# A change to a kernel

A Trainium2 kernel in raw Bass. Each change is traced through the code before it is run; then its result is given, and at the end why.

## The inputs

From the reference program:

~~~python
D_MODEL = 1024
BATCH = 1
SEQ = 512
DEPTH = 2
PLE_DIM = 256
N_EVEN = (DEPTH + 1) // 2
N_ODD = DEPTH // 2
RG_WIDTH = 512
RG_BLOCKS = 8
RG_BLOCK = RG_WIDTH // RG_BLOCKS
RG_CONV = 4
RG_C = 8.0
ML_HEADS = 4
ML_HEAD_DIM = 128
ML_WIDTH = ML_HEADS * ML_HEAD_DIM
ML_CONV = 4
ML_CHUNK = 64
HY_IN = 2 * RG_WIDTH + 4 * ML_WIDTH + 2 * ML_HEADS
HY_MIX = RG_WIDTH + ML_WIDTH
AT_HEADS = 16
AT_KV_HEADS = 4
AT_HEAD_DIM = 64
WINDOW = 128
ROPE_THETA = 10000.0
AT_QKV = (AT_HEADS + 2 * AT_KV_HEADS) * AT_HEAD_DIM
FF_DIM = 3 * D_MODEL
FF_CONV = 3
EPS = 1e-6
N_MIXERS = 4
MACARON_W = 0.5
D_FF = 2816
ROPE_BASE = 10000.0
REL_BUCKETS = 32
REL_MAX_DIST = 128
MLA_HEADS = 16
MLA_Q_RANK = 384
MLA_KV_RANK = 256
MLA_NOPE = 64
MLA_ROPE = 32
MLA_V = 64
MLA_Q_BLOCK = 128
RWKV_HEAD = 64
RWKV_HEADS = D_MODEL // RWKV_HEAD
RWKV_DECAY_LORA = 64
RWKV_A_LORA = 64
RWKV_GATE_LORA = 160
RWKV_GN_EPS = 64e-5
MOBA_HEADS = 16
MOBA_HEAD_DIM = D_MODEL // MOBA_HEADS
MOBA_BLOCK = 256
def setup_inputs(seed=0):
    out = dict(first_inputs(seed))
    for name, value in second_inputs(seed + 1).items():
        if name != "x":
            out[name + "_2"] = value
    return out
def setup_inputs(seed=0):
    import zlib
    import numpy as np
    out = dict(_drawn_inputs(seed))
    spreads = {}
    factors = {'norm_ple': 4.528,
     'rg_b_a': 8.0,
     'rg_b_x': 8.0,
     'ml_conv_b': 6.232,
     'at_q_norm': 8.0,
     'at_k_norm': 8.0,
     'at_sinks': 4.555,
     'ff_conv_b': 3.777,
     'mla_q_norm_2': 8.0,
     'mla_kv_norm_2': 4.984,
     'rwkv_wd1_2': 5.166,
     'rwkv_wd2_2': 4.75,
     'rwkv_a0_2': 4.839,
     'rwkv_gn_w_2': 12.382,
     'rwkv_gn_b_2': 29.003,
     'rwkv_k_k_2': 2.773,
     'rwkv_r_k_2': 3.326}
    for name, (base, spread) in spreads.items():
        noise = np.random.default_rng([zlib.crc32(name.encode()), seed]).standard_normal(out[name].shape)
        drawn = base * np.exp(spread * noise) if base else spread * noise
        out[name] = jnp.asarray(drawn.astype(out[name].dtype))
    for name, factor in factors.items():
        out[name] = (out[name] * factor).astype(out[name].dtype)
    return out
~~~

## The kernel

This version passes the check below. Parts that the changes do not touch are left out, as marked.

~~~python
from contextlib import ExitStack
import numpy as np
import concourse.bass as bass
from concourse import mybir
F32 = mybir.dt.float32
I32 = mybir.dt.int32
ALU = mybir.AluOpType
ACT = mybir.ActivationFunctionType
AX = mybir.AxisListType.X
P = 128
T = 512
NB = T // P
DB = 1024 // P
RING = 3
TILE = 16
# ... lines 16 to 20 left out
LORA_G = 160
DECAY = float(np.exp(-0.5))
STAGES = []
def stage(name, products, smalls, blocks):
    STAGES.append((name, products, smalls, blocks))
# ... lines 26 to 53 left out
stage("mla", 0, 0, 0)
stage("mla_out", DB, 0, DB * DB)
second_ffn(8)
# ... lines 57 to 64 stand in the diff
def starts():
    at, m, s, w = {}, 0, 0, 0
    for name, products, smalls, blocks in STAGES:
        at[name] = (m, s, w)
# ... lines 69 to 71 left out
AT = starts()
# ... lines 73 to 78 left out
PARTS_TAKEN = ("P6", "P7", "P5", "P4", "P3")
HY_PARTS = {"conv": (0, 96), "gates": (160, 8), "v": (168, 32), "o": (128, 32), "g": (96, 32)}
HY_PRODUCTS = {"conv": 0, "gates": 12, "v": 14, "o": 18, "g": 22}
# ... lines 82 to 87 stand in the diff
def stream():
    tiles, place, skipped, plain = [], {}, 0, None
    for name, _, _, blocks in STAGES:
        w, n = AT[name][2], int("".join(c for c in name if c.isdigit()) or -1)
        if name == f"up{n}" and n in QUARTERED:
            for p in range(QUARTERED[n]):
                of = []
# ... lines 95 to 101 left out
            plain = None
        elif name == f"down{n}" and n in DOWNS:
# ... lines 104 to 108 left out
            plain = None
        else:
            order = range(blocks)
            if name == "hy_in":
# ... lines 113 to 119 stand in the diff
                place[w + b] = (len(tiles) - 1, plain)
                at, of = w + b + skipped, tiles[-1][1]
# ... lines 122 to 131 stand in the diff
    return tiles, place
STREAM, PLACE = stream()
TILE_OF = {what: n for n, (what, _) in enumerate(STREAM) if what}
QUARTER_TILES = {what: g for g, what in enumerate(TILE_OF)}
# ... lines 136 to 145 stand in the diff
    return sum(len(pieces(t)) for t in range(n % RING, n + 1, RING))
def plain_tiles(n):
    return sum(what is None for what, _ in STREAM[:n + 1])
def part_order():
    part, taken, copied = {}, {}, {}
    for n, ff in QUARTERED.items():
        up, down, tiles = f"up{n}", f"down{n}", len(chunks(ff))
# ... lines 153 to 195 left out
VAT, NV = {}, 0
for _name, _n in VECTORS.items():
# ... lines 198 to 205 stand in the diff
    NC += _n
def constants():
# ... lines 208 to 216 left out
    turn = np.zeros((P, P))
    for j in range(64, 96):
        turn[j + 16 if j < 80 else j - 16, j] = -1.0 if j < 80 else 1.0
# ... lines 220 to 229 stand in the diff
    c["sel"] = sel.reshape(P, 512)
    k = np.arange(2 * P)
# ... lines 232 to 240 stand in the diff
        def sb(name, *shape):
            return ctx.enter_context(nc.sbuf_tensor(name, [P, *shape], F32))
        names = {}
        def S(name):
            if name not in names:
                names[name] = ctx.enter_context(nc.semaphore(name))
            return names[name]
        X = sb("residual", DB, T)
        H = sb("normed", DB, T)
        A = sb("area_a", 24, T)
        B = sb("area_b", 24, T)
        ring = sb("weight_ring", RING, TILE * P)
        TM = sb("temporary", 4, T)
        SQ = sb("squares", 2, T)
        RB = sb("rstd", T)
        PT = sb("per_layer_input", 2, T)
        D = sb("area_d", 10, T)
# ... lines 258 to 263 stand in the diff
        SC = D[:, 5:8, :].rearrange("p a t -> p (a t)")
        SA = D[:, 8:10, :]
        bank = [ctx.enter_context(nc.psum_tensor(f"bank{b}", [P, T], F32)) for b in range(8)]
        def vec(name, j):
            return V[:, VAT[name] + j, :]
        def const(name, j=0, n=P):
            return C[:, CAT[name] + j * n:CAT[name] + (j + 1) * n]
        product_full, small_full = S("product_full"), S("small_full")
        product_done = [S(f"product_done{b}") for b in range(4)]
        small_done = [S(f"small_done{b}") for b in range(4)]
        def pbank(m):
            return bank[m % 4]
        def sbank(s):
            return bank[4 + s % 4]
        def full(eng, m):
            eng.wait_ge(product_full, m + 1)
        def done(eng, m):
            eng.wait_ge(product_done[m % 4], m // 4 + 1)
        def sfull(eng, s):
            eng.wait_ge(small_full, s + 1)
        def sdone(eng, s):
            eng.wait_ge(small_done[s % 4], s // 4 + 1)
# ... lines 286 to 358 left out
        def hy_in(what, j=0):
            return AT["hy_in"][0] + HY_PRODUCTS[what] + j
        HY_SMALL = {}
        for what, heads in (("rg", range(8)), ("columns", (0,)), ("rows", range(8)), ("scores", (0, 1)), ("sums", (0,)),
                            ("scores", (2,)), ("sums", (1,)), ("square", (0,)), ("scores", (3,)), ("sums", (2,)),
                            ("square", (1,)), ("sums", (3,)), ("square", (2, 3))):
# ... lines 365 to 367 left out
        def hy_small(what, hd=0, part=0):
# ... lines 369 to 378 left out
        def at_columns(what, w):
            o = 16 * ("max", "sum", "sink", "one").index(what) + 4 * (w % 4)
            return SM[:, o:o + 4]
        def at_scores(v):
            return AT["at"][0] + v
# ... lines 384 to 393 stand in the diff
        MLAG = 3
        def mla_scores(u):
# ... lines 396 to 405 left out
        STEPS = [(c, g) for c in range(NB) for g in range(4)]
        HEAD = 64
        low_scratch = nc.dram_tensor("low_scratch", (P, 64 * P), F32).ap()
        inverse_scratch = nc.dram_tensor("inverse_scratch", (2, 2, P, 1024), F32).ap()
        def rw_in(what, j=0):
            return AT["rw_in"][0] + RW_PRODUCTS[what] + (2 * j if what in ("w2", "a2") else j)
        def rw_in_small(what, j):
            return AT["rw_in"][1] + {"spread": 0, "low": 8, "bonus": 40}[what] + j
        def mixed_with(what, k):
            place = ("k", "w1", "a1", "g", "v", "r").index(what)
            return 2 * DB + 2 * k + place - 1 if what in ("a1", "g") else DB * place + k + 1
        KEY_SUMS, KEY_NORM = bank[4][:, 0:64], D[:, 9, 416:480]
        def chunk(c):
            return slice(c * P, (c + 1) * P)
        def by_head(x):
            return x.rearrange("p (e t) -> p e t", t=P)
# ... lines 422 to 433 left out
        LOW32 = D[:, 2, :]
# ... lines 435 to 440 left out
        TOK = [flat[:, 768 * q:768 * q + 768].rearrange("p (b t) -> p b t", t=P) for q in range(2)]
        Z = D[:, 5, 256:512].rearrange("p (z v) -> p z v", v=HEAD)
        U = D[:, 9, 256:512].rearrange("p (e v) -> p e v", v=HEAD)
        START = [D[:, 0, 256 * q:256 * q + 256].rearrange("p (b t) -> p b t", t=P) for q in range(2)]
        STATE = RB[:, :].rearrange("p (j v) -> p j v", v=HEAD)
# ... lines 446 to 458 stand in the diff
            for k in range(DB):
                sp.dma_start(X[:, k, :], X_T[k * P:(k + 1) * P, :]).then_inc(S(f"x_landed{k}"), 16)
            sp.dma_start(C[:, :], io["constants"]).then_inc(S("constants_landed"), 16)
            tiles = io["weights"]
            rw_tile = PLACE[AT["rw_in"][2] + RW_PARTS["k"][0]][0]
            def store_low(g):
                for c in range(NB):
# ... lines 466 to 468 left out
                    sp.dma_start(low_scratch[:, n * T:(n + 1) * T], staging(n)).then_inc(S(f"low_stored{n % 2}"), 16)
# ... lines 470 to 484 left out
            def load_step(i):
# ... lines 486 to 493 left out
                for n, into in ((0, D32), (1, D32T)):
                    for b in range(4):
# ... lines 496 to 498 left out
                        sp.dma_start(by_head(into[i % 2])[rows, :, rows], source).then_inc(S(f"step_landed{i % 2}"), 16)
                n = NB * g + c
                sp.dma_start(LOW_T[i % 2], low_scratch[:, n * T:(n + 1) * T]).then_inc(S(f"step_landed{i % 2}"), 16)
            for n, (_, _) in enumerate(STREAM):
# ... lines 503 to 516 left out
                if n >= RING:
                    before = STREAM[n - RING][0]
                    if before is None:
# ... lines 520 to 528 stand in the diff
                sp.wait_ge(S("result_ready"), k + 1)
                sp.dma_start(io["out"][k * P:(k + 1) * P, :], H[:, k, :]).then_inc(S("result_stored"), 16)
            sp.wait_ge(S("result_stored"), 16 * DB)
        @block.gpsimd
        def _(po):
# ... lines 534 to 539 left out
            po.dma_start(PT[:, :, :], io["p"][0]).then_inc(S("p0_landed"), 16)
            for h in range(4):
                for j in range(NB):
                    po.wait_ge(S("ml_exp"), 4 * h + j + 1)
                    w = B[:, 12 + 4 * (h % 2) + j, j * P:(j + 1) * P]
                    po.tensor_tensor(w, w, const("upto"), ALU.mult).then_inc(S("ml_masked"), 1)
# ... lines 546 to 570 left out
            po.dma_start(PT[:, :, :], io["p"][1]).then_inc(S("p1_landed"), 16)
# ... lines 572 to 595 left out
            def invert(h, steps):
# ... lines 597 to 606 left out
                for j in range(31):
                    below, upto = 31 - j, j + 1
                    part = rank_one[:, 0:below * upto].rearrange("p (t s) -> p t s", s=upto)
# ... lines 610 to 612 left out
                    po.tensor_tensor(part, column, row, ALU.mult).then_inc(S("inverse_step"), 1)
# ... lines 614 to 620 left out
            by_token = KEY_NORM.rearrange("p (t h) -> p t h", h=16)
            po.wait_ge(S("key_rstd"), 1)
            for j in range(DB):
                if j >= 2:
                    sfull(po, rw_in_small("spread", j - 2))
# ... lines 626 to 639 stand in the diff
        def _(pe):
            at = {"m": 0, "s": 0, "w": 0, "free_inc": 0, "open": 0}
            def mm(out, lhsT, rhs, start, stop, inc=None):
                i = pe.matmul(out, lhsT, rhs, start=start, stop=stop)
                if inc is not None:
                    i.then_inc(inc, 1)
                elif at["free_inc"]:
                    i.then_inc(tile_used, at["free_inc"])
                    at["free_inc"] = 0
            def weight(n=1):
                w = at["w"]
                tile, b = PLACE[w]
                assert PLACE[w + n - 1] == (tile, b + n - 1)
                if b == 0:
                    at["free_inc"], at["open"] = at["free_inc"] + at["open"], 1
                    tile_landed(pe, tile)
                at["w"] = w + n
                return ring[:, tile % RING, b * P:(b + n) * P]
            def product():
                m = at["m"]
                at["m"] += 1
                if m >= 4:
                    pe.wait_ge(product_done[m % 4], m // 4)
                return m
            def small():
                s = at["s"]
                at["s"] += 1
                if s >= 4:
                    pe.wait_ge(small_done[s % 4], s // 4)
                return s
            def begin(name):
# ... lines 671 to 677 stand in the diff
                    pe.wait_ge(small_done[3], at["s"] // 4)
                if n in (3, 6):
                    fill(norm_bank, T, T)
# ... lines 681 to 709 left out
            def token_major(rhs_of, kb, cols, ready):
                ms = []
# ... lines 712 to 742 left out
            def part(out, left, right, ni, begins, ends, ready=None):
# ... lines 744 to 747 left out
            def quarter(what, name, p, ni, i0, source, sums, begins, ends, ready=None):
# ... lines 749 to 860 left out
            def square_sum(hd):
                s = small()
                pe.wait_ge(S("ml_square"), hd + 1)
                mm(sbank(s)[:, :], const("ones"), SQ[:, hd % 2, :], True, True, small_full)
# ... lines 865 to 909 left out
            def square_sum(j):
                s = small()
                pe.wait_ge(S("at_square"), j + 1)
                mm(sbank(s)[:, :], const("halves"), SQ[:, j % 2, :], True, True, small_full)
# ... lines 914 to 1082 left out
            def spread(j):
                s = small()
                pe.wait_ge(S("key_widened"), j + 1)
                for t in range(NB):
                    mm(sbank(s)[:, t * P:(t + 1) * P], SQ[:, j % 2, t * P:(t + 1) * P],
                       const("ident"), True, True, small_full if t == NB - 1 else None)
# ... lines 1089 to 1130 left out
            for j in range(8):
                ms = [product(), product()]
# ... lines 1133 to 1167 left out
            def low64(i):
# ... lines 1169 to 1180 left out
            def to_z(i):
                c, g = STEPS[i]
                ms = [product(), product()]
# ... lines 1184 to 1188 left out
            def to_y(i):
                c, g = STEPS[i]
                ms = [product(), product()]
# ... lines 1192 to 1194 left out
                for n, left in enumerate((B, A)):
                    for b in range(2):
                        for half in range(2):
                            rows, j, o = slice(64 * half, 64 * half + 64), 2 * g + b, (2 * n + b) * P
                            mm(pbank(ms[half])[:, o:o + P], left[rows, 8 + j, chunk(c)], A[rows, j, chunk(c)], True, True,
                               product_full if n and b else None)
            def token_values(i):
# ... lines 1202 to 1209 stand in the diff
                for n, x in enumerate((B, A)):
                    for b in range(2):
                        q = 2 * n + b
                        t = pe.transpose(pbank(m)[:, q * P:(q + 1) * P], x[:, 8 + 2 * g + b, chunk(c)], const("ident"))
                t.then_inc(product_full, 1)
# ... lines 1215 to 1256 left out
            def state(i):
                tok = TOK[i % 2]
                s = small()
                done(pe, RW_PRODUCT["keys", i])
                halves = slice(0, 64), slice(64, P)
                for b in range(2):
                    for half, rows in enumerate(halves):
                        mm(sbank(s)[rows, 64 * b:64 * b + 64], tok[:, b, rows], U[:, 2 * half + b, :], True, False)
# ... lines 1265 to 1270 stand in the diff
            to_y(0)
            low64(0)
# ... lines 1273 to 1275 left out
            for i in range(16):
# ... lines 1277 to 1283 left out
                u(i)
                if more:
# ... lines 1286 to 1335 stand in the diff
                        (lambda k: done(pe, gn_gate(k))) if j == 0 else settled)
            norm_sum(11)
# ... lines 1338 to 1342 left out
        def _(act):
            count = {"n": 0}
            def a(out, in_, func, **kw):
                return act.activation(out, in_, func, **kw)
            def own(i):
                count["n"] += 1
                i.then_inc(S("scalar_step"), 1)
                act.wait_ge(S("scalar_step"), count["n"])
            def took(i, m):
                i.then_inc(product_done[m % 4], 1)
            def stook(i, s):
                i.then_inc(small_done[s % 4], 1)
            def square(n, i):
# ... lines 1356 to 1364 left out
                a(SQ[:, i % 2, :], X[:, k, :], ACT.Square).then_inc(S("square_ready"), 1)
            def norm(n, first=0):
# ... lines 1367 to 1373 left out
                a(ROOT, norm_bank[:, 0:NB], ACT.Sqrt, scale=1 / 1024, bias=vec("eps", 0)).then_inc(S("norm_root"), 1)
                for k in range(1, DB if 6 <= n < 12 else 0):
                    act.wait_ge(S("normed_scaled"), (DB - 1) * (n - 6) + k)
                    a(H[:, k, :], H[:, k, :], ACT.Identity, bias=MODS[:, 24 * (n - 6) + k, :]).then_inc(S("normed_ready"), 1)
            def ada_load(g):
# ... lines 1379 to 1382 left out
                act.dma_start(w[:, 0:k * P], io["weights"][b // TILE][:, b % TILE * P:]).then_inc(ada_landed[g % 2], 16)
                act.dma_start(w[:, k * P:24 * P], io["weights"][b // TILE + 1][:, 0:(24 - k) * P])\
                    .then_inc(ada_landed[g % 2], 16)
            def up_gelu(n, layer):
# ... lines 1387 to 1392 left out
                for p in range(FF1):
# ... lines 1394 to 1396 left out
                    a(copy_of("p1", p), part_bank("P1"), ACT.Identity).then_inc(part_copied, 1)
# ... lines 1398 to 1563 left out
            def up_silu(n):
# ... lines 1565 to 1574 left out
                tiles = len(chunks(ff))
                for q in range(DB // 2):
# ... lines 1577 to 1579 left out
                    a(copy_of("p1", q), part_bank("P1"), ACT.Identity).then_inc(part_copied, 1)
# ... lines 1581 to 1590 left out
            for j in range(5):
# ... lines 1592 to 1596 left out
                a(SQ[:, j % 2, :], B[:, 16 + j, :], ACT.Square).then_inc(S("mla_square"), 1)
# ... lines 1598 to 1608 left out
            scale = float(96 ** -0.5)
            for w in range(8 * NB + MLAG - 1):
                for half in range(2):
                    if w < 8 * NB:
# ... lines 1613 to 1616 left out
                        a(mla_probs(u), mla_scores(u)[:, 0:(n + 1) * P], ACT.Exp, scale=scale,
                          bias=mla_columns("max", w)[:, half:half + 1],
                          accum_out=mla_columns("sum", w)[:, half:half + 1]).then_inc(S("mla_exp"), 1)
# ... lines 1620 to 1632 left out
            for j in range(DB + 1):
# ... lines 1634 to 1637 left out
                if j >= 1:
# ... lines 1639 to 1641 left out
                    a(SQ[:, (j - 1) % 2, :], B[:, j - 1, :], ACT.Square).then_inc(S("kk_square"), 1)
# ... lines 1643 to 1647 left out
            a(KEY_NORM, KEY_NORM, ACT.Sqrt).then_inc(S("key_root"), 1)
            for j, (out, rows) in enumerate(((PT[:, 0, :], P), (PT[0:32, 1, :], 32))):
# ... lines 1650 to 1655 stand in the diff
                    full(act, m)
                    took(a(B[:, first + j, :], pbank(m)[:, :], ACT.Sigmoid, bias=vec(name, j)), m)
# ... lines 1658 to 1689 left out
            def start(i):
                act.wait_ge(S("rw_carried"), i - 3)
# ... lines 1692 to 1695 left out
                        .then_inc(S("rw_start"), 1)
            def token_major_copies(i):
# ... lines 1698 to 1712 stand in the diff
            for i, (c, g) in enumerate(STEPS):
                s = RW_SMALL["z", i]
                sfull(act, s)
                stook(a(Z, sbank(s)[:, 0:256].rearrange("p (z v) -> p z v", v=HEAD), ACT.Identity), s)
                if i + 1 < 16:
# ... lines 1718 to 1737 stand in the diff
        @block.vector
        def _(dve):
# ... lines 1740 to 1742 left out
            ts, tt, stt = dve.tensor_scalar, dve.tensor_tensor, dve.scalar_tensor_tensor
            def own(i):
                count["n"] += 1
                i.then_inc(S("vector_step"), 1)
                dve.wait_ge(S("vector_step"), count["n"])
            def took(i, m):
                i.then_inc(product_done[m % 4], 1)
            def stook(i, s):
                i.then_inc(small_done[s % 4], 1)
            def norm(n, gain, shift=None, out=None, between=None):
                dve.wait_ge(S("norm_root"), n + 1)
                dve.reciprocal(RSTD, ROOT).then_inc(S("rstd_ready"), 1)
# ... lines 1755 to 1766 left out
            def add_square(n, i):
                if 1 <= i < 6:
# ... lines 1769 to 1771 left out
                    tt(RB[:, :], SQ[:, 0, :] if i == 1 else RB[:, :], SQ[:, i % 2, :], ALU.add).then_inc(S("squares_added"), 1)
# ... lines 1773 to 1792 left out
            def ada_half(layer, h):
# ... lines 1794 to 1799 left out
                for k in range(4 * (h % 2), 4 * (h % 2) + 4):
                    part, c = w[:, k:24:DB, :], SM[:, 80 + k:81 + k]
# ... lines 1802 to 1813 left out
                def gated(p):
                    dve.wait_ge(S("gelu_ready"), done_taps + p + 1)
                    tt(A[:, p, :], GATE, upper_of(p), ALU.mult).then_inc(part_taken, 1)
# ... lines 1817 to 1970 left out
            def gated(hd):
                sdone(dve, hy_small("sums", hd, 0))
                sdone(dve, hy_small("square", hd))
                own(dve.reciprocal(TM[:, 1, :], TM[:, 1, :]))
                own(stt(TM[:, 2, :], A[:, hd, :], vec("ml_norm", hd), TM[:, 1, :], ALU.mult, ALU.mult))
                done(dve, hy_in("o", hd))
                tt(B[:, hd, :], TM[:, 2, :], A[:, 8 + hd, :], ALU.mult).then_inc(S("y_ml"), 1)
# ... lines 1978 to 2104 left out
                def gated(p):
                    part_is_copied(dve, name, p, "act")
                    part_is_taken(dve, name, p, "P3")
                    tt(A[:, p, :], GATE, UPPER, ALU.mult).then_inc(part_taken, 1)
                    if p % 2:
                        part_is_taken(dve, name, p, "MUL")
                        hidden_sum(ff, p // 2)
# ... lines 2112 to 2182 left out
            for j0, n, name in ((0, 3, "mla_q_norm"), (3, 2, "mla_kv_norm")):
# ... lines 2184 to 2186 left out
                for j in range(n):
                    b = B[:, 16 + j0 + j, :]
                    stt(b, b, vec(name, j), t, ALU.mult, ALU.mult).then_inc(S("mla_normed"), 1)
# ... lines 2190 to 2196 left out
            tt(kr, kr, TM[64:96, 2, :], ALU.add).then_inc(S("mla_key"), 1)
# ... lines 2198 to 2213 left out
            scale = float(96 ** -0.5)
            for w in range(8 * NB + MLAG + 1):
                if w < 8 * NB:
                    n, most = w % NB, mla_columns("max", w)
                    for half in range(2):
                        u = 2 * w + half
# ... lines 2220 to 2226 stand in the diff
                if 1 <= w <= 8 * NB:
                    dve.wait_ge(S("mla_exp"), 2 * w)
                    dve.reciprocal(mla_columns("one", w - 1), mla_columns("sum", w - 1)).then_inc(S("mla_one_over"), 1)
# ... lines 2230 to 2253 left out
            for j in range(DB):
                done(dve, rw_in("k", j))
                ts(B[:, j, :], A[:, 8 + j, :], vec("rwkv_k_k", j), None, ALU.mult).then_inc(S("kk_raw"), 1)
# ... lines 2257 to 2265 left out
            dve.reciprocal(KEY_NORM, KEY_NORM).then_inc(S("key_rstd"), 1)
# ... lines 2267 to 2285 left out
            def scaled(j):
# ... lines 2287 to 2292 left out
                tt(B[:, 8 + j, :], B[:, 8 + j, :], TM[:, j % 2, :], ALU.mult).then_inc(S("rw_scaled"), 1)
# ... lines 2294 to 2302 left out
            dve.memset(TM[:, :, :], 0.0).then_inc(S("blocks_cleared"), 1)
# ... lines 2304 to 2308 left out
            def bonus(j):
# ... lines 2310 to 2324 left out
            def each(m):
                return m.unsqueeze(1).to_broadcast([P, 4, P])
# ... lines 2327 to 2333 stand in the diff
                stook(tt(D64, by_head(D32[i % 2])[0:64, :, 0:64], sbank(s)[0:64, 0:256].rearrange("p (e t) -> p e t", t=64),
                         ALU.add), s)
# ... lines 2336 to 2354 left out
            def carry(i):
                c, g = STEPS[i]
                sdone(dve, RW_SMALL["state", i - 4])
# ... lines 2358 to 2363 stand in the diff
            to_y(0)
            inverse64(0)
            for i, (c, g) in enumerate(STEPS):
# ... lines 2367 to 2377 left out
                s = RW_SMALL["u", i]
                sfull(dve, s)
# ... lines 2380 to 2413 stand in the diff
            add_quartered("down11", 5)
            norm(12, lambda k: vec("final_g", k), out=S("result_ready"))
# ... lines 2416 to 2423 left out
def _gate_up(w, half):
    order = np.arange(2 * half).reshape(2, half // P, P).transpose(1, 0, 2).reshape(-1)
    return _blocks(w[:, order])
def _weights(i):
    hy, at = i["hy_w_in"][0], i["at_w_qkv"][0]
# ... lines 2429 to 2432 left out
        own = np.concatenate([_gate_up(i["ff_w_up"][l], 3072), _blocks(i["ff_w_down"][l])]).reshape(24, 24, P, P)
# ... lines 2434 to 2466 left out
def _vectors(i):
    def cols(a):
        return np.asarray(a, np.float32).reshape(-1, P).T
    b = i["hy_b_in"][0]
    gates = np.zeros((P, 2), np.float32)
# ... lines 2472 to 2486 left out
    half = np.float32(10000.0) ** (-np.arange(32, dtype=np.float32) * np.float32(2.0 / 64))
# ... lines 2488 to 2492 left out
    return np.concatenate([v[n] for n in VECTORS], axis=1)[:, :, None].astype(np.float32, copy=False)
# ... lines 2494 to 2501 left out
def kernel(**inputs):
# ... lines 2503 to 2523 left out
    for name, a in arrays.items():
        dt = I32 if name == "positions" else F32
        io[name] = nc.dram_tensor(f"in_{name}_dram", a.shape, dt, kind="ExternalInput").ap()
    io["out"] = nc.dram_tensor("out_dram", (1024, T), F32, kind="ExternalOutput").ap()
# ... lines 2528 to 2530 left out
~~~

## The check

Each version is built for the chip and then run in the instruction-level simulator with its race detector on. The run must end, and the outputs must be finite and agree with the reference within bounds. A version can fail by a data race, a semaphore race, a deadlock, NaN or inf, wrong values, a read of memory that it has not written, or a refusal by the build. The simulator fills memory that was never written with NaN and refuses most reads of bytes that still belong to an earlier tile.

## Change 1, to the kernel above

~~~diff
--- before.py
+++ after.py
@@ -57,8 +57,8 @@
 second_ffn(9)
 stage("norm10", 0, 0, 0)
 stage("rw_in", 24 + 2 + 16 + 2, 8 + 32 + 8, 24 * DB + 2 * DB + 16 + 2 * DB)
-stage("rw", 7 * 16, 8 * 16, 0)
-stage("rw_g", 8 + 1, 16, 16)
+stage("rw", 7 * 16 - 4, 8 * 16 - 4 + 15, 0)
+stage("rw_g", 8, 1 + 8, 16)
 stage("rw_out", DB, 0, DB * DB)
 second_ffn(11)
 stage("norm12", 0, 0, 0)
@@ -82,6 +82,7 @@
 RW_PARTS = {"k": (64, 64), "w1": (192, 8), "a1": (200, 8), "g": (208, 16), "w2": (224, 8), "a2": (232, 8),
             "v": (128, 64), "r": (0, 64)}
 RW_PRODUCTS = {"k": 0, "w1": 8, "a1": 9, "g": 10, "w2": 12, "a2": 13, "v": 28, "r": 36}
+GATE_BLOCKS = [8 * h + b for h in range(2) for b in (0, 2, 4, 6, 1, 3, 5, 7)]
 LOW_BESIDE = {2: 0, 3: 1, 4: 2, 5: 3}
 def chunks(ff):
     return [(k, min(8, ff - k)) for k in range(0, ff, 8)]
@@ -113,7 +114,14 @@
                 order = [b for first, n_blocks in HY_PARTS.values() for b in range(first, first + n_blocks)]
             if name == "rw_in":
                 order = [b for first, n_blocks in RW_PARTS.values() for b in range(first, first + n_blocks)]
+            if name == "rw_g":
+                order = GATE_BLOCKS
             for b in order:
+                quarter = b % 8 // 2 if name == "rw_g" and b % 2 else None
+                if quarter:
+                    place[w + b] = (len(tiles) - 1, plain - 1)
+                    tiles[-1][1].append((plain - 1, 1, w + b + skipped, quarter))
+                    continue
                 if plain is None or plain == TILE:
                     tiles.append((None, []))
                     plain = 0
@@ -122,10 +130,11 @@
                 if name in ("down1", "down4"):
                     i = b + 2 * FF1 * DB
                     at = AT[f"up{n}"][2] + skipped + 48 * (i // 24) + i % 24
-                if of and of[-1][2] + of[-1][1] == at and not (name == "rw_in" and b == RW_PARTS["a2"][0]):
+                if quarter is None and of and len(of[-1]) == 3 and of[-1][2] + of[-1][1] == at \
+                        and not (name == "rw_in" and b == RW_PARTS["a2"][0]):
                     of[-1] = (of[-1][0], of[-1][1] + 1, of[-1][2])
                 else:
-                    of.append((plain, 1, at))
+                    of.append((plain, 1, at) if quarter is None else (plain, 1, at, quarter))
                 plain += 1
             if name in ("down1", "down4"):
                 skipped += FFN_BLOCKS
@@ -136,10 +145,10 @@
 QUARTER_NAMES = list(TILE_OF)
 def pieces(n):
     out = []
-    for a, length, w in STREAM[n][1]:
+    for a, length, w, *quarter in STREAM[n][1]:
         while length:
             k = min(length, TILE - w % TILE)
-            out.append((a, k, w // TILE, w % TILE))
+            out.append((a, k, w // TILE, w % TILE, *quarter))
             a, length, w = a + k, length - k, w + k
     return out
 def landings(n):
@@ -198,8 +207,7 @@
     VAT[_name] = NV
     NV += _n
 CONSTS = {"ident": 128, "ones": 128, "halves": 128, "turn": 128, "turn_mla": 128, "upto": 128,
-          "before_t": 128, "before": 128, "level": 7 * 128, "level0_t": 128, "sel": 512,
-          "band": 256, "causal": 512, "pick": 4 * NB}
+          "before_t": 128, "level5": 128, "centre": 128, "heads": 64, "of_heads": 256, "sel": 512, "band": 256, "causal": 128, "pick": 4 * NB}
 CAT, NC = {}, 0
 for _name, _n in CONSTS.items():
     CAT[_name] = NC
@@ -220,10 +228,14 @@
     c["turn_mla"] = turn
     c["upto"] = (i[:, None] <= i[None, :]) * 1.0
     c["before_t"] = (i[:, None] < i[None, :]) * 1.0
-    c["before"] = (i[:, None] > i[None, :]) * 1.0
-    c["level"] = np.concatenate([((i[:, None] >> n) % 2 == 1) * ((i[None, :] >> n) == (i[:, None] >> n) - 1)
-                                 for n in range(7)], axis=1) * 1.0
-    c["level0_t"] = c["level"][:, :P].T
+    c["level5"] = ((i[:, None] >> 5) % 2 == 1) * ((i[None, :] >> 5) == (i[:, None] >> 5) - 1) * 1.0
+    c["centre"] = c["ident"] - c["halves"] / 64
+    heads, of_heads = np.zeros((P, 2, 32)), np.zeros((P, 2, P))
+    for q in range(2):
+        for e in range(2):
+            heads[64 * e:64 * e + 64, q, 2 * q + e] = 1.0
+            of_heads[2 * q + e::32, q, 64 * e:64 * e + 64] = 1.0
+    c["heads"], c["of_heads"] = heads.reshape(P, 64), of_heads.reshape(P, 256)
     sel = np.zeros((P, 4, P))
     for h in range(4):
         sel[h, h, :] = 1.0
@@ -232,9 +244,7 @@
     band = (k[None, :] > i[:, None]) & (k[None, :] <= i[:, None] + P)
     c["band"] = np.where(band, 0.0, -1e30)
     c["pick"] = np.broadcast_to(np.eye(NB).reshape(1, 4 * NB), (P, 4 * NB))
-    causal = np.zeros((P, 512))
-    causal[:, 384:] = np.where(i[None, :] <= i[:, None], 0.0, -1e30)
-    c["causal"] = causal
+    c["causal"] = np.where(i[None, :] <= i[:, None], 0.0, -1e30)
     return np.concatenate([c[n] for n in CONSTS], axis=1).astype(np.float32)
 def build(nc, io):
     with ExitStack() as ctx:
@@ -258,6 +268,8 @@
         RW = D[:, 0:5, :]
         V = sb("vector_columns", NV, 1)
         C = sb("constant_matrices", NC)
+        SQY = sb("step_squares", 2, P)
+        GV = sb("group_variances", T)
         MODS = sb("modulations", 144, 1)
         GS = sb("modulated_gains", 48, 1)
         SM = sb("small_columns", 96)
@@ -384,10 +396,9 @@
         def at_small(what, v):
             return AT["at"][1] + AT_ORDER[what, v]
         def gn_small(what, j):
-            return AT["rw_g"][1] + {"mean": 0, "spread": 8}[what] + j
+            return AT["rw_g"][1] + {"sum": 0, "spread": 1}[what] + j
         def gn_gate(j):
-            return AT["rw_g"][0] + j + (j >= 2)
-        GN_SUMS, GN_RSTD = AT["rw_g"][0] + 2, D[:, 9, 416:480]
+            return AT["rw_g"][0] + j
         def at_in_small(what, b):
             s = AT["at_in"][1]
             return s + ((2 * b - 1 if b else 0) if what == "sum" else 2 * b + 2 - (b == 11))
@@ -446,13 +457,15 @@
         RW_SMALL, RW_PRODUCT = {}, {}
         for i in range(-1, 16):
             for what, step in (("low32", i + 1), ("z", i), ("inv32", i + 1), ("inv32_t", i + 1), ("u", i),
-                               ("low64", i + 1), ("state", i), ("inv64_t", i + 1)):
+                               ("low64", i + 1), ("state", i if i < 12 else -1), ("inv64_t", i + 1),
+                               ("sum", i if i < 15 else -1)):
                 if 0 <= step < 16:
                     RW_SMALL[what, step] = AT["rw"][1] + len(RW_SMALL)
             for what, step in (("to_z0", i + 1), ("to_z1", i + 1), ("to_y0", i + 1), ("to_y1", i + 1), ("y", i),
-                               ("values", i + 1), ("keys", i + 1)):
+                               ("values", i + 1), ("keys", i + 1 if i + 1 < 12 else -1)):
                 if 0 <= step < 16:
                     RW_PRODUCT[what, step] = AT["rw"][0] + len(RW_PRODUCT)
+        RW_SMALL["sum", 15] = gn_small("sum", 0)
         block = ctx.enter_context(nc.Block())
         @block.sync
         def _(sp):
@@ -520,9 +533,11 @@
                         sp.wait_ge(tile_used, plain_tiles(n - RING))
                     else:
                         part_is_full(sp, *before, "P4")
-                for at, k, tile, place in pieces(n):
+                for at, k, tile, place, *quarter in pieces(n):
                     lower = n == rw_tile + 6 and at == 8
                     rows, of = (slice(64, P), slice(0, 64)) if lower else (slice(0, P), slice(0, P))
+                    for r in quarter:
+                        rows, of = slice(32 * r, 32 * r + 32), slice(0, 32)
                     sp.dma_start(ring[rows, n % RING, at * P:(at + k) * P], tiles[tile][of, place * P:(place + k) * P])\
                         .then_inc(landed[n % RING], 16)
             for k in range(DB):
@@ -626,14 +641,11 @@
                 po.tensor_copy(SQ[:, j % 2, :].rearrange("p (t h f) -> p t h f", h=2, f=64),
                                by_token[:, :, 2 * j:2 * j + 2].unsqueeze(3).to_broadcast([P, NB, 2, 64]))                    .then_inc(S("key_widened"), 1)
             invert(1, invert(0, 0))
-            by_token = GN_RSTD.rearrange("p (t h) -> p t h", h=16)
-            po.wait_ge(S("gn_rstd"), 1)
+            po.wait_ge(S("gn_shifted"), DB)
             for j in range(DB):
-                if j >= 2:
-                    sfull(po, gn_small("spread", j - 2))
-                po.tensor_copy(SQ[:, j % 2, :].rearrange("p (t h f) -> p t h f", h=2, f=64),
-                               by_token[:, :, 2 * j:2 * j + 2].unsqueeze(3).to_broadcast([P, NB, 2, 64]))\
-                    .then_inc(S("gn_widened"), 1)
+                y = TM[:, j % 4, :]
+                po.wait_ge(S("gn_scaled"), j + 1)
+                po.tensor_tensor(y, y, B[:, 16 + j, :], ALU.add).then_inc(S("gn_added"), 1)
             full(po, AT["rw_out"][0])
             weight_sums_of(11)
         @block.tensor
@@ -671,7 +683,7 @@
                 assert (at["m"], at["s"], at["w"]) == AT[name], (name, at, AT[name])
             def fill(out, *widths):
                 for n in widths:
-                    pe.matmul(out[:, 0:n], const("ident"), C[:, CAT["level"]:CAT["level"] + n], start=True, stop=True)
+                    pe.matmul(out[:, 0:n], const("ident"), C[:, CAT["sel"]:CAT["sel"] + n], start=True, stop=True)
             def norm_sum(n):
                 begin(f"norm{n}")
                 if at["s"] >= 4:
@@ -1202,8 +1214,8 @@
                 c, g = STEPS[i]
                 m = product()
                 for b in range(2):
-                    t = pe.transpose(pbank(m)[:, b * P:(b + 1) * P], A[:, 16 + 2 * g + b, chunk(c)], const("ident"))
-                t.then_inc(product_full, 1)
+                    mm(pbank(m)[:, b * P:(b + 1) * P], A[:, 16 + 2 * g + b, chunk(c)], const("centre"), True, True,
+                       product_full if b else None)
             def token_keys(i):
                 c, g = STEPS[i]
                 m = product()
@@ -1265,6 +1277,13 @@
                     for half, rows in enumerate(halves):
                         mm(sbank(s)[rows, 64 * b:64 * b + 64], tok[:, 2 + b, rows], tok[:, 4 + b, rows], False, True,
                            small_full if half and b else None)
+            def square_sum(i):
+                s = small()
+                pe.wait_ge(S("gn_square"), i + 1)
+                for b in range(2):
+                    j = 2 * STEPS[i][1] + b
+                    rows = slice(32 * (j % 4), 32 * (j % 4) + 32)
+                    mm(sbank(s)[rows, 0:P], const("heads", j // 4, 32), SQY[:, b, :], True, True, small_full if b else None)
             low32(0)
             to_z(0)
             inverse32(0)
@@ -1286,50 +1305,39 @@
                     to_y(i + 1)
                     low64(i + 1)
                 y(i)
-                state(i)
+                if i < 12:
+                    state(i)
                 if more:
                     token_values(i + 1)
                     inverse64(i + 1)
-                    token_keys(i + 1)
+                    if i + 1 < 12:
+                        token_keys(i + 1)
+                    square_sum(i)
             begin("rw_g")
-            for half in range(2):
-                for i in range(12, 16):
-                    done(pe, RW_PRODUCT["y", i])
-            def mean(j):
-                s = small()
-                mm(sbank(s)[:, :], const("halves"), A[:, j, :], True, True, small_full)
-            def gate(j):
-                m = product()
-                for k in range(2):
-                    rows = P if k == 0 else LORA_G - P
-                    mm(pbank(m)[:, :], weight()[0:rows, :], PT[0:rows, k, :], k == 0, k == 1, product_full if k else None)
-            mean(0)
-            mean(1)
-            gate(0)
-            gate(1)
-            sums = product()
-            for j in range(DB):
-                pe.wait_ge(S("gn_square"), j + 1)
-                for t in range(NB):
-                    mm(pbank(sums)[:, 16 * t + 2 * j:16 * t + 2 * j + 2], SQ[:, j % 2, t * P:(t + 1) * P],
-                       const("halves")[:, 0:P:64], True, True,
-                       None if t < NB - 1 else S("gn_summed") if j < DB - 1 else product_full)
-                if j + 2 < DB:
-                    mean(j + 2)
-            gate(2)
-            def spread(j):
-                s = small()
-                pe.wait_ge(S("gn_widened"), j + 1)
-                for t in range(NB):
-                    mm(sbank(s)[:, t * P:(t + 1) * P], SQ[:, j % 2, t * P:(t + 1) * P],
-                       const("ident"), True, True, small_full if t == NB - 1 else None)
-            spread(0)
-            spread(1)
-            for j in range(DB):
-                if j + 3 < DB:
-                    gate(j + 3)
-                if j + 2 < DB:
-                    spread(j + 2)
+            w0 = at["w"]
+            def gates(h):
+                ms = [product() for r in range(4)]
+                for r in range(4):
+                    at["w"] = w0 + 8 * h + 2 * r
+                    mm(pbank(ms[r])[:, :], weight(), PT[:, 0, :], True, False)
+                at["w"] = w0 + 8 * h + 1
+                w = weight()
+                pe.wait_ge(S("gate_rows_copied"), 48)
+                for r in range(4):
+                    rows = slice(32 * r, 32 * r + 32)
+                    mm(pbank(ms[r])[:, :], w[rows, :], PT[rows, 1, :], False, True, product_full)
+            def spreads(h):
+                ss = [small() for r in range(4)]
+                pe.wait_ge(S("gn_rstd"), 2)
+                for r in range(4):
+                    rows = slice(32 * r, 32 * r + 32)
+                    mm(sbank(ss[r])[:, :], const("of_heads", h)[rows, :], GV[rows, :], True, True, small_full)
+            gates(0)
+            square_sum(15)
+            spreads(0)
+            spreads(1)
+            gates(1)
+            at["w"] = AT["rw_out"][2]
             begin("rw_out")
             for j in range(DB):
                 project(lambda k: B[:, k, :], DB,
@@ -1650,6 +1658,9 @@
                 m = rw_in("g", j)
                 full(act, m)
                 took(a(out, pbank(m)[0:rows, :], ACT.Sigmoid), m)
+            done(act, rw_in("g", 1))
+            for r in range(1, 4):
+                act.dma_start(PT[32 * r:32 * r + 32, 1, :], PT[0:32, 1, :]).then_inc(S("gate_rows_copied"), 16)
             for j in range(DB):
                 for what, first, name in (("w2", 16, "rwkv_w0"), ("a2", 8, "rwkv_a0")):
                     m = rw_in(what, j)
@@ -1698,15 +1709,18 @@
                 m = RW_PRODUCT["values", i]
                 full(act, m)
                 took(a(TOK[i % 2][:, 4:6, :], pbank(m)[:, 0:256].rearrange("p (b t) -> p b t", t=P), ACT.Identity), m)
-                m = RW_PRODUCT["keys", i]
-                full(act, m)
-                took(a(TOK[i % 2][:, 0:4, :], by_head(pbank(m)[:, :]), ACT.Identity), m)
+                if i < 12:
+                    m = RW_PRODUCT["keys", i]
+                    full(act, m)
+                    took(a(TOK[i % 2][:, 0:4, :], by_head(pbank(m)[:, :]), ACT.Identity), m)
             def low64_copy(i):
                 s = RW_SMALL["low64", i]
                 sfull(act, s)
                 if i:
                     sfull(act, RW_SMALL["inv64_t", i - 1])
                 stook(a(LOW64, sbank(s)[64:128, 0:256].rearrange("p (e t) -> p e t", t=64), ACT.Identity), s)
+            def gn_root(cols):
+                a(GV[:, cols], GV[:, cols], ACT.Sqrt, scale=1 / 64, bias=vec("gn_eps", 0)).then_inc(S("gn_root"), 1)
             act.wait_ge(S("inverse_stored"), 32)
             low64_copy(0)
             token_major_copies(0)
@@ -1718,20 +1732,24 @@
                     if STEPS[i + 1][0]:
                         start(i + 1)
                     low64_copy(i + 1)
+                if i < DB:
+                    sdone(act, rw_in_small("bonus", i))
+                    a(B[:, 16 + i, :], B[:, 16 + i, :], ACT.Identity, bias=vec("rwkv_gn_b", i)).then_inc(S("gn_shifted"), 1)
+                if i == 15:
+                    a(SM[:, 62:63], vec("gn_eps", 0), ACT.Sqrt)
+                    act.wait_ge(S("gn_sum"), 12)
+                    gn_root(slice(0, 3 * P))
                 m = RW_PRODUCT["y", i]
                 full(act, m)
-                took(a(A[:, 2 * g:2 * g + 2, chunk(c)], pbank(m)[:, 0:256].rearrange("p (b t) -> p b t", t=P),
-                       ACT.Identity), m)
+                if i:
+                    sfull(act, RW_SMALL["sum", i - 1])
+                y = pbank(m)[:, 0:256].rearrange("p (b t) -> p b t", t=P)
+                a(SQY[:, :, :], y, ACT.Square).then_inc(S("gn_square"), 1)
+                took(a(A[:, 2 * g:2 * g + 2, chunk(c)], y, ACT.Identity), m)
                 if i + 1 < 16:
                     token_major_copies(i + 1)
-            a(SM[:, 62:63], vec("gn_eps", 0), ACT.Sqrt)
-            for j in range(DB):
-                act.wait_ge(S("gn_centred"), j + 1)
-                if j >= 2:
-                    act.wait_ge(S("gn_summed"), j - 1)
-                a(SQ[:, j % 2, :], A[:, j, :], ACT.Square).then_inc(S("gn_square"), 1)
-            full(act, GN_SUMS)
-            took(a(GN_RSTD, pbank(GN_SUMS)[:, 0:64], ACT.Sqrt, scale=1 / 64, bias=vec("gn_eps", 0)), GN_SUMS)
+            act.wait_ge(S("gn_sum"), 16)
+            gn_root(slice(3 * P, T))
             norm(11)
             up_silu(11)
             norm(12, 6)
@@ -2220,7 +2238,7 @@
                         scores = mla_scores(u)[:, 0:(n + 1) * P]
                         own_keys = scores[:, n * P:(n + 1) * P]
                         dve.wait_ge(S("mla_scored"), u + 1)
-                        own(tt(own_keys, own_keys, C[:, CAT["causal"] + 384:CAT["causal"] + 512], ALU.add))
+                        own(tt(own_keys, own_keys, const("causal"), ALU.add))
                         i = dve.tensor_reduce(most[:, half:half + 1], scores, AX, ALU.max)
                         own(i)
                     ts(most, most, -scale, None, ALU.mult).then_inc(S("mla_minus_max"), 1)
@@ -2327,7 +2345,7 @@
             def low32(i):
                 s = RW_SMALL["low32", i]
                 sfull(dve, s)
-                stook(tt(by_head(LOW32), by_head(sbank(s)[:, :]), each(const("level", 5)), ALU.mult), s)
+                stook(tt(by_head(LOW32), by_head(sbank(s)[:, :]), each(const("level5")), ALU.mult), s)
             def inverse32(i):
                 s = RW_SMALL["inv32", i]
                 sfull(dve, s)
@@ -2358,6 +2376,17 @@
                 for b in range(2):
                     st = ts(STATE[:, 2 * g + b, :], STATE[:, 2 * g + b, :], CARRY[:, 2 * g + b, c:c + 1], None, ALU.mult)
                 st.then_inc(S("rw_carried"), 1)
+            def group_sum(i):
+                c, g = STEPS[i]
+                s = RW_SMALL["sum", i]
+                rows = slice(64 * (g % 2), 64 * (g % 2) + 64)
+                v, part = GV[rows, chunk(c)], sbank(s)[rows, 0:P]
+                sfull(dve, s)
+                if g >= 2:
+                    dve.wait_ge(S("gn_sum"), i - 1)
+                (tt(v, v, part, ALU.add) if g >= 2 else dve.tensor_copy(v, part)).then_inc(S("gn_sum"), 1)
+                dve.wait_ge(S("gn_sum"), i + 1)
+                dve.memset(SM[:, 61:62], 0.0).then_inc(small_done[s % 4], 1)
             low32(0)
             to_z(0)
             inverse32(0)
@@ -2380,34 +2409,41 @@
                 stook(dve.tensor_copy(U, sbank(s)[:, 0:256].rearrange("p (e v) -> p e v", v=HEAD)), s)
                 if more:
                     to_y(i + 1)
-                s = RW_SMALL["state", i]
-                sfull(dve, s)
-                part = sbank(s)[:, 0:P].rearrange("p (b v) -> p b v", v=HEAD)
-                st = STATE[:, 2 * g:2 * g + 2, :]
-                if c:
-                    dve.wait_ge(S("rw_carried"), i - 3)
-                    i_ = tt(st, st, part, ALU.add)
-                else:
-                    i_ = dve.tensor_copy(st, part)
-                stook(i_, s)
+                if i < 12:
+                    s = RW_SMALL["state", i]
+                    sfull(dve, s)
+                    part = sbank(s)[:, 0:P].rearrange("p (b v) -> p b v", v=HEAD)
+                    st = STATE[:, 2 * g:2 * g + 2, :]
+                    if c:
+                        dve.wait_ge(S("rw_carried"), i - 3)
+                        i_ = tt(st, st, part, ALU.add)
+                    else:
+                        i_ = dve.tensor_copy(st, part)
+                    stook(i_, s)
                 if more:
                     inverse64(i + 1)
+                    group_sum(i)
+            dve.wait_ge(S("gn_root"), 1)
+            dve.reciprocal(GV[:, 0:3 * P], GV[:, 0:3 * P]).then_inc(S("gn_rstd"), 1)
+            group_sum(15)
+            dve.wait_ge(S("gn_root"), 2)
+            dve.reciprocal(GV[:, 3 * P:T], GV[:, 3 * P:T]).then_inc(S("gn_rstd"), 1)
+            def gated(j):
+                dve.wait_ge(S("gn_added"), j + 1)
+                full(dve, gn_gate(j))
+                took(tt(B[:, j, :], TM[:, j % 4, :], pbank(gn_gate(j))[:, :], ALU.mult), gn_gate(j))
+            for i in range(12, 16):
+                done(dve, RW_PRODUCT["y", i])
             for j in range(DB):
-                s = gn_small("mean", j)
+                s = gn_small("spread", j)
                 sfull(dve, s)
-                stook(stt(A[:, j, :], sbank(s)[:, :], -1 / 64, A[:, j, :], ALU.mult, ALU.add), s)
-                sdone(dve, s)
-                dve.memset(SM[:, 61:62], 0.0).then_inc(S("gn_centred"), 1)
-            done(dve, GN_SUMS)
-            dve.reciprocal(GN_RSTD, GN_RSTD).then_inc(S("gn_rstd"), 1)
-            for j in range(DB):
-                y, s = TM[:, j % 2, :], gn_small("spread", j)
-                sfull(dve, s)
-                stook(stt(y, A[:, j, :], vec("rwkv_gn_w", j), sbank(s)[:, :], ALU.mult, ALU.mult), s)
-                sdone(dve, s)
-                own(stt(y, y, vec("rwkv_gn_b", j), B[:, 16 + j, :], ALU.add, ALU.add))
-                full(dve, gn_gate(j))
-                took(tt(B[:, j, :], y, pbank(gn_gate(j))[:, :], ALU.mult), gn_gate(j))
+                stt(TM[:, j % 4, :], A[:, j, :], vec("rwkv_gn_w", j), sbank(s)[:, :], ALU.mult, ALU.mult)\
+                    .then_inc(S("gn_scaled"), 1)
+                dve.wait_ge(S("gn_scaled"), j + 1)
+                dve.memset(SM[:, 61:62], 0.0).then_inc(small_done[s % 4], 1)
+                if j:
+                    gated(j - 1)
+            gated(DB - 1)
             add_gated("rw_out", 4)
             norm2(11, 5)
             up_silu(11)
~~~

### Trace

1. Hunks in order.
 - Stage counts: `rw` 108 products and 139 smalls; `rw_g` 8 and 9.
 - `GATE_BLOCKS`, `stream`, `pieces`, SP load: blocks that carry a 32-row quarter.
 - `CONSTS`/`constants`: `before`, `level`, `level0_t` go; `level5`, `centre`, `heads`, `of_heads` come; `causal` shrinks to 128.
 - New SBUF: `SQY` (1 KiB), `GV` (2 KiB).
 - `gn_small`, `gn_gate`, `RW_SMALL`, `RW_PRODUCT` renumbered; `state` and `keys` stop at step 11, `sum` is added.
 - Pool: adds `B[:, 16 + j]` into `TM[j % 4]`.
 - PE: `fill` from `sel`, centred `token_values`, `square_sum`, `gates`, `spreads`.
 - ACT: three PT copies, `gn_shifted`, `SQY`, `gn_root`.
 - DVE: `causal`, `level5`, `group_sum`, reciprocals, `gated`.

2. Space. Removed columns are 128 + 896 + 128 + 384 = 1536; added are 128 + 128 + 64 + 256 = 576. That saves 3840 bytes per partition, against 3072 for `SQY` and `GV`. The total falls.

3. Stream. The `rw_in` parts sum to 240 blocks, which is 15 tiles, so `rw_g` opens a tile at slot 0. For h = 0, blocks 0, 2, 4, 6 take slots 0 to 3. Block 1 has quarter 0, which is falsy, so it takes slot 4 and is appended as a 4-tuple through `quarter is None` being false. Blocks 3, 5, 7 go to `plain - 1` = 4 with quarters 1, 2, 3. h = 1 takes slots 5 to 9, and `rw_out` starts at slot 10. Could a merge swallow a quarter? `len(of[-1]) == 3` refuses it, for block 8 and for the first `rw_out` block alike.

4. Landing. Every 4-tuple becomes a piece with k = 1, and `landings` sums `len(pieces(t))`, so its DMA is counted. Quarter r writes rows 32r to 32r+31 from source rows 0 to 31, which are the 32 rows of the 160 beyond 128. Four quarters fill slot 4.

5. Weight bookkeeping. `gates(0)` begins at w0 with b == 0, so `tile_landed` is waited there; slots 4 to 9 need no further wait. `at["w"] = AT["rw_out"][2]` satisfies `begin`. From slot 10, `rw_out` has six blocks left in this tile. `project` is left out; a single-block `weight()` crosses safely, and whether it takes more is not visible.

6. Gate operands. PE reads `PT[rows, 1, :]` after `gate_rows_copied` reaches 48 = 3 × 16, the full count of all three DMAs. Their source is ordered by `done(act, rw_in("g", 1))`. Rows 32 to 127 held the old per-layer input; product g1 full comes after PE's earlier matmuls. The Trainium skill's TensorE page allows row tiles at 0, 32, 64, 96, and the four row tiles write four different banks, which avoids its PSUM row-tile collision.

7. Numbering. Iteration i of PE issues smalls low32, z, inv32, inv32_t, u, low64, state, inv64_t, sum. The table puts `sum` after `inv64_t`, and PE calls `square_sum(i)` after `inverse64(i + 1)`. Counts: 8 × 16 − 4 + 15 = 139; products 112 − 4 = 108. `sum` 15 is `gn_small("sum", 0)`, issued first among the `rw_g` smalls. Key and state lookups past 11: `carry(15)` asks for state 11, `token_major_copies` is guarded, and the printed `state` is called only for i < 12.

8. Are later state and keys dispensable? `start(i)` for i = 12..15 needs carried states built from steps 8 to 11. No later chunk reads states 12 to 15. `rw_carried` still reaches 12.

9. Centring. `A.T @ centre` gives token-major values minus each head's mean, since `halves / 64` averages 64 features. State, u and y are linear in the values along that feature axis, so y has head mean zero. The square sum is then the variance sum, and `scale=1 / 64` with `gn_eps` reproduces the former root. The bonus does not read TOK's values in the printed lines.

10. Head selection. j = 2g + b. For j = 5: rows 32 to 63, `heads` block 1, columns 2 and 3. `group_sum` at g = 2 uses rows 0 to 63, matching j = 4, 5; g = 0, 1 copy all 128 rows and g = 2, 3 add. M = 32 writes every row of the quadrant, so no unset row is read; unused rows are zero and become 1/sqrt(eps), finite. `of_heads` block h picks rows 2h + e, so spread j = 4h + r is right.

11. `SQY` reuse. ACT at step i waits `sfull(sum, i - 1)` before overwriting; PE waits `gn_square` i + 1 before reading. Step 0 has no reader; step 15 waits sum 14, issued in PE iteration 14.

12. Does a loop of waits arise in the steps? `sum` i needs the small four earlier, u(i) before step 12, retired by DVE beforehand. `inv32_t` of the next iteration needs `sum` i's release by `group_sum(i)`, which DVE runs at the end of iteration i. ACT squares y(i) before anything waiting on that sum. The ring advances.

13. GV. `gn_sum` 12 means columns 0 to 383 are complete; root and reciprocal there touch no column of steps 12 to 15. The second root waits 16, DVE's second reciprocal waits `gn_root` 2, and spreads wait `gn_rstd` 2.

14. Tail. For its banks `gates(0)` needs only step products; `square_sum(15)` precedes `spreads(0)`. Spread 3's bank is released by `group_sum(15)`, independent of spreads. Spreads 4 to 7 need releases at j = 0..3; those run through `gated(2)`, with gates 0 to 3 already issued. Gates 4 to 7 need `gated(3)` at j = 4, possible once spread 4 exists. `gated(4)` at j = 5 then finds its gate. No cycle.

15. TM. Pool writes `TM[j % 4]` after `gn_scaled`; DVE multiplies after `gn_added`. Slot 0 is rewritten at j = 4, after `gated(0)` at j = 1. All four slots may hold the old 32-blocks, but `sfull` of a spread comes after PE's last step reads. The printed definitions do not show every holder.

16. `B[:, 16 + i]`. ACT waits `sdone(act, rw_in_small("bonus", i))`, then adds the bias; Pool waits `gn_shifted` 8. Closing this needs `bonus` to release its bank on the instruction that writes B or on a later DVE compute instruction. That body is left out; the write multiplies by a PSUM sum, which fits, but is not printed.

17. A reads. DVE waits `done` for y 12 to 15; ACT is strict FIFO by the PSUM page, so y 15's release follows earlier copies. `rw_out` waits `done(pe, gn_gate(k))`, attached to the write of `B[:, k, :]`.

18. Other operands: `fill` reads 512 columns at `sel`, exactly its width. `tt(v, v, part)` has one PSUM input and equal start partitions; Pool touches only SBUF.

19. Weighing. No fault follows from the printed lines. The riskiest new access is ACT's in-place bias on `B[:, 16 + i]`, ordered by `sdone(act, rw_in_small("bonus", i))`; next is the unaligned `rw_out` start, supported by `PLACE`. The forecast is that the version should pass, with residual doubt in `bonus` and `project`.

Verdict before the run: it passes the check (chance of passing: 77 in 100).

### Result

The version passed the check. It also gave the right result on a Trainium2 chip.

## Why change 1 passed

A near version deadlocked:

~~~text
DeadlockException: Deadlock detected!
simulate(): machine quiescent with 43 timeline(s) still parked — deadlock:
  core 0 I-1047: parked on SemWait { wait: SyncWait { sync_type: semaphore, id: 113, ant_name: Some("tile_used"), wait_mode: sem_ge_imm, wait_value: Some(90), wait_reg: None }, receive_overhead_ns: 0 }
  core 0 I-14103: parked on SemWait { wait: SyncWait { sync_type: semaphore, id: 105, ant_name: Some("product_done3"), wait_mode: sem_ge_imm, wait_value: Some(87), wait_reg: None }, receive_overhead_ns: 29 }
[cut]
~~~

From that version to this one:

~~~diff
--- before.py
+++ after.py
@@ -1336,6 +1336,6 @@
             square_sum(15)
             spreads(0)
+            spreads(1)
             gates(1)
-            spreads(1)
             at["w"] = AT["rw_out"][2]
             begin("rw_out")
~~~

The fragile place is PE's order after `begin("rw_g")`, where two four-bank rings meet in one DVE loop.

`gates(1)` opens with four calls of `product()`, each waiting for the product four earlier. All of gates 0 to 3 must therefore be retired before its first matmul. DVE runs `gated(j - 1)` only after `sfull(dve, s)` of `gn_small("spread", j)`, so `gated(3)` stands behind spread 4. Spread 4 comes from `spreads(1)`. The printed `spreads(1)` before `gates(1)` supplies it. Apart from `gn_rstd` 2, which `spreads(0)` has already waited for, `spreads(1)` waits only for the bank releases at j = 0 to 3, which need `gated(0)` and `gated(1)` and so only gates 0 and 1, already issued.

The near version puts `gates(1)` first. Gates 0 to 2 can be retired, gate 3 cannot, and PE never reaches spread 4. That fits the park on `product_done3` at 87: the wait is likely PE's fourth `product()` call, since the message prints no engine. The `tile_used` park at 90 is likely SP waiting for a weight slot that the stalled PE cannot free.

The rule comes from the code: PE issues in order, and each product or small waits for the release of the one four earlier in its ring.

The trace in hindsight. The forecast was right. Step 14 decided it: gates 4 to 7 need `gated(3)`, which needs spread 4, and PE issues `spreads(1)` first. One clause there is false: "those run through `gated(2)`". The release at j = 3 precedes `gated(2)` in program order, so the releases at j = 0 to 3 need only `gated(0)` and `gated(1)`; the conclusion stands.

Steps 5 and 16 rested on left-out lines, the bodies of `project` and `bonus`, and step 15 on buffer holders not fully printed. The pass with the race detector on settles those doubts for the simulated run.

To carry over. When PE work on two bank rings is regrouped into blocks of four, check that everything the consumer loop needs in order to free the first ring's banks is issued before the block that waits for all four of them.
